# FFN chunk loop: new PSUM bank assignment for the four down-projection slabs, with earlier release of the next chunk's up-projection

A Trainium2 kernel in raw Bass, reviewed for correctness before it was run.

## The reference

~~~python
import functools
import jax, jax.numpy as jnp
from jax import lax
import numpy as np
D_MODEL = 2048
BATCH = 1
SEQ = 256
DEPTH = 1
DEC_BATCH = 8
DEC_SEQ = 8
PAST_LEN = 1024
PAGE_SIZE = 128
N_HEADS = 16
QK_NOPE = 128
QK_ROPE = 64
QK_DIM = QK_NOPE + QK_ROPE
V_DIM = 128
KV_LORA = 512
ROPE_BASE = 10000.0
ATTN_SCALE = QK_DIM ** -0.5
Q_BLOCK = 128
POOL_WINDOWS = (2, 4, 8, 16)
N_POOL_GROUPS = len(POOL_WINDOWS)
POOL_WIDTH = D_MODEL // 2
POOL_GROUP = POOL_WIDTH // N_POOL_GROUPS
POOL_BUF = max(POOL_WINDOWS) - 1
D_FF = 5632
CONV_W = 3
EPS = 1e-6
Q_COLS = N_HEADS * QK_DIM
N_BRANCHES = 2
SPLITS = (Q_COLS, Q_COLS + KV_LORA, Q_COLS + KV_LORA + QK_ROPE, Q_COLS + KV_LORA + QK_ROPE + POOL_WIDTH)
IN_WIDTH = SPLITS[-1] + N_BRANCHES * D_MODEL
kernel_name = 'mla_pool_gated_hybrid_step'
def rmsnorm(x, g):
    xf = x.astype(jnp.float32)
    y = xf * lax.rsqrt(jnp.mean(xf * xf, axis=-1, keepdims=True) + EPS)
    return (y * g.astype(jnp.float32)).astype(x.dtype)
def rope(x, pos):
    half = QK_ROPE // 2
    inv = ROPE_BASE ** (-jnp.arange(half, dtype=jnp.float32) / half)
    ang = pos[:, None] * inv[None, :]
    shape = (1, pos.shape[0]) + (1,) * (x.ndim - 3) + (half,)
    c = jnp.cos(ang).reshape(shape)
    s = jnp.sin(ang).reshape(shape)
    xf = x.astype(jnp.float32)
    x1, x2 = xf[..., :half], xf[..., half:]
    return jnp.concatenate([x1 * c - x2 * s, x1 * s + x2 * c], axis=-1).astype(x.dtype)
def mla_prompt(q_nope, q_rope, c_kv, k_rope, w_uk, w_uv):
    B, S = q_nope.shape[:2]
    k_nope = jnp.einsum('bsr,rhd->bshd', c_kv, w_uk)
    v = jnp.einsum('bsr,rhd->bshd', c_kv, w_uv)
    nb = S // Q_BLOCK
    qn_b = q_nope.reshape(B, nb, Q_BLOCK, N_HEADS, QK_NOPE).transpose(1, 0, 2, 3, 4)
    qr_b = q_rope.reshape(B, nb, Q_BLOCK, N_HEADS, QK_ROPE).transpose(1, 0, 2, 3, 4)
    kpos = jnp.arange(S)
    def one_block(args):
        i, qn, qr = args
        s = (jnp.einsum('bqhd,bkhd->bhqk', qn, k_nope)
             + jnp.einsum('bqhr,bkr->bhqk', qr, k_rope)).astype(jnp.float32) * ATTN_SCALE
        qpos = i * Q_BLOCK + jnp.arange(Q_BLOCK)
        mask = kpos[None, :] <= qpos[:, None]
        s = jnp.where(mask[None, None], s, -jnp.inf)
        p = jax.nn.softmax(s, axis=-1).astype(v.dtype)
        return jnp.einsum('bhqk,bkhd->bqhd', p, v)
    o = lax.map(one_block, (jnp.arange(nb), qn_b, qr_b))
    return o.transpose(1, 0, 2, 3, 4).reshape(B, S, N_HEADS, V_DIM)
def mla_sample(q_nope, q_rope, c_new, kr_new, w_uk, w_uv, cache_c, cache_kr, page_table):
    T = q_nope.shape[1]
    n_past = page_table.shape[1] * PAGE_SIZE
    lpos = jnp.arange(n_past + T)
    tpos = n_past + jnp.arange(T)
    mask = lpos[None, :] <= tpos[:, None]
    def one_seq(args):
        qn, qr, cn, krn, pages = args
        c_all = jnp.concatenate([cache_c[pages].reshape(n_past, KV_LORA), cn.astype(cache_c.dtype)], axis=0)
        kr_all = jnp.concatenate([cache_kr[pages].reshape(n_past, QK_ROPE), krn.astype(cache_kr.dtype)], axis=0)
        q_lat = jnp.einsum('thd,rhd->thr', qn, w_uk)
        s = (jnp.einsum('thr,lr->htl', q_lat, c_all)
             + jnp.einsum('thr,lr->htl', qr, kr_all)).astype(jnp.float32) * ATTN_SCALE
        s = jnp.where(mask[None], s, -jnp.inf)
        p = jax.nn.softmax(s, axis=-1).astype(c_all.dtype)
        o_lat = jnp.einsum('htl,lr->thr', p, c_all)
        return jnp.einsum('thr,rhd->thd', o_lat, w_uv)
    return lax.map(one_seq, (q_nope, q_rope, c_new, kr_new, page_table))
def pool_mix(u, buf, pos0, w_pool_group, pool_scale):
    B, T, C = u.shape
    ext = jnp.concatenate([buf.astype(u.dtype), u], axis=1)
    cs = jnp.cumsum(ext.astype(jnp.float32), axis=1)
    cs = jnp.concatenate([jnp.zeros((B, 1, C), jnp.float32), cs], axis=1)
    end = cs[:, POOL_BUF + 1:]
    pos = pos0 + jnp.arange(T, dtype=jnp.float32)
    outs = []
    for g, w in enumerate(POOL_WINDOWS):
        sl = slice(g * POOL_GROUP, (g + 1) * POOL_GROUP)
        start = cs[:, POOL_BUF + 1 - w: POOL_BUF + 1 - w + T, sl]
        cnt = jnp.minimum(pos + 1.0, float(w))[None, :, None]
        outs.append((end[..., sl] - start) / cnt - u[..., sl].astype(jnp.float32))
    pooled = jnp.stack(outs, axis=2).astype(u.dtype)
    y = jnp.einsum('btgc,gcd->btgd', pooled, w_pool_group).reshape(B, T, C) * pool_scale
    return y, ext[:, -POOL_BUF:]
def conv_ffn(h, buf, w_up, conv_w, conv_b, w_down):
    T = h.shape[1]
    z = h @ w_up
    a, v = z[..., :D_FF], z[..., D_FF:]
    ext = jnp.concatenate([buf.astype(a.dtype), a], axis=1)
    conv = conv_b
    for k in range(CONV_W):
        conv = conv + conv_w[k] * ext[:, k:k + T]
    hid = jax.nn.silu(conv) * v
    return hid @ w_down, ext[:, -(CONV_W - 1):]
def trunk_layer(x, pos0, attend, pool_buf, conv_buf, norm_attn_g, w_in, b_gates, kv_norm_g, w_uk, w_uv,
                w_attn_out, w_pool_group, pool_scale, w_pool_out, w_o, norm_ffn_g, w_up, conv_w, conv_b, w_down):
    B, S, _ = x.shape
    h = rmsnorm(x, norm_attn_g)
    z = h @ w_in
    q, c_kv, k_rope, u_pool, z_gate = jnp.split(z, SPLITS, axis=-1)
    pos = pos0 + jnp.arange(S, dtype=jnp.float32)
    q = q.reshape(B, S, N_HEADS, QK_DIM)
    q_nope = q[..., :QK_NOPE]
    q_rope = rope(q[..., QK_NOPE:], pos)
    c_kv = rmsnorm(c_kv, kv_norm_g)
    k_rope = rope(k_rope, pos)
    o_attn = attend(q_nope, q_rope, c_kv, k_rope, w_uk, w_uv).reshape(B, S, N_HEADS * V_DIM)
    o_pool, new_pool = pool_mix(u_pool, pool_buf, pos0, w_pool_group, pool_scale)
    gates = jax.nn.sigmoid((z_gate.reshape(B, S, N_BRANCHES, D_MODEL) + b_gates).astype(jnp.float32)).astype(x.dtype)
    merged = gates[:, :, 0] * (o_attn @ w_attn_out) + gates[:, :, 1] * (o_pool @ w_pool_out)
    x = x + merged @ w_o
    f, new_conv = conv_ffn(rmsnorm(x, norm_ffn_g), conv_buf, w_up, conv_w, conv_b, w_down)
    x = x + f
    return x, c_kv, k_rope, new_pool, new_conv
def setup_inputs(seed: int = 0) -> dict:
    key = jax.random.key(seed)
    ks = jax.random.split(key, 32)
    f32 = jnp.float32
    def nrm(k, shape, scale):
        return jax.random.normal(k, shape, f32) * scale
    n_pages = PAST_LEN // PAGE_SIZE
    n_used = DEC_BATCH * n_pages
    n_phys = (n_used * 5) // 4
    page_table = jax.random.permutation(ks[0], n_phys)[:n_used].reshape(DEC_BATCH, n_pages).astype(jnp.int32)
    L = DEPTH
    return {
        'x_prompt': nrm(ks[1], (BATCH, SEQ, D_MODEL), 1.0),
        'x_sample': nrm(ks[2], (DEC_BATCH, DEC_SEQ, D_MODEL), 1.0),
        'cache_kv_latent': nrm(ks[3], (L, n_phys, PAGE_SIZE, KV_LORA), 1.0),
        'cache_k_rope': nrm(ks[4], (L, n_phys, PAGE_SIZE, QK_ROPE), 1.0),
        'page_table': page_table,
        'state_pool': nrm(ks[5], (L, DEC_BATCH, POOL_BUF, POOL_WIDTH), 1.0),
        'state_conv': nrm(ks[6], (L, DEC_BATCH, CONV_W - 1, D_FF), 1.0),
        'norm_attn_g': 1.0 + nrm(ks[7], (L, D_MODEL), 0.02),
        'w_in': nrm(ks[8], (L, D_MODEL, IN_WIDTH), D_MODEL ** -0.5),
        'b_gates': nrm(ks[9], (L, N_BRANCHES, D_MODEL), 0.02),
        'kv_norm_g': 1.0 + nrm(ks[10], (L, KV_LORA), 0.02),
        'w_uk': nrm(ks[11], (L, KV_LORA, N_HEADS, QK_NOPE), KV_LORA ** -0.5),
        'w_uv': nrm(ks[12], (L, KV_LORA, N_HEADS, V_DIM), KV_LORA ** -0.5),
        'w_attn_out': nrm(ks[13], (L, N_HEADS * V_DIM, D_MODEL), (N_HEADS * V_DIM) ** -0.5),
        'w_pool_group': nrm(ks[14], (L, N_POOL_GROUPS, POOL_GROUP, POOL_GROUP), POOL_GROUP ** -0.5),
        'pool_scale': 1.0 + nrm(ks[15], (L, POOL_WIDTH), 0.02),
        'w_pool_out': nrm(ks[16], (L, POOL_WIDTH, D_MODEL), POOL_WIDTH ** -0.5),
        'w_o': nrm(ks[17], (L, D_MODEL, D_MODEL), D_MODEL ** -0.5),
        'norm_ffn_g': 1.0 + nrm(ks[18], (L, D_MODEL), 0.02),
        'w_up': nrm(ks[19], (L, D_MODEL, 2 * D_FF), D_MODEL ** -0.5),
        'conv_w': nrm(ks[20], (L, CONV_W, D_FF), CONV_W ** -0.5),
        'conv_b': nrm(ks[21], (L, D_FF), 0.02),
        'w_down': nrm(ks[22], (L, D_FF, D_MODEL), D_FF ** -0.5),
        'norm_final_g': 1.0 + nrm(ks[23], (D_MODEL,), 0.02),
    }
def reference(x_prompt, x_sample, cache_kv_latent, cache_k_rope, page_table, state_pool, state_conv,
              norm_attn_g, w_in, b_gates, kv_norm_g, w_uk, w_uv, w_attn_out, w_pool_group, pool_scale,
              w_pool_out, w_o, norm_ffn_g, w_up, conv_w, conv_b, w_down, norm_final_g):
    yp, ys = x_prompt, x_sample
    n_past = page_table.shape[1] * PAGE_SIZE
    kvp, krp, kvs, krs, plp, pls, cvp, cvs = [], [], [], [], [], [], [], []
    for l in range(DEPTH):
        lw = (norm_attn_g[l], w_in[l], b_gates[l], kv_norm_g[l], w_uk[l], w_uv[l], w_attn_out[l],
              w_pool_group[l], pool_scale[l], w_pool_out[l], w_o[l], norm_ffn_g[l], w_up[l], conv_w[l],
              conv_b[l], w_down[l])
        B = yp.shape[0]
        pool0 = jnp.zeros((B, POOL_BUF, POOL_WIDTH), yp.dtype)
        conv0 = jnp.zeros((B, CONV_W - 1, D_FF), yp.dtype)
        yp, c_p, r_p, pool_p, conv_p = trunk_layer(yp, 0, mla_prompt, pool0, conv0, *lw)
        attend_s = functools.partial(mla_sample, cache_c=cache_kv_latent[l], cache_kr=cache_k_rope[l],
                                     page_table=page_table)
        ys, c_s, r_s, pool_s, conv_s = trunk_layer(ys, n_past, attend_s, state_pool[l], state_conv[l], *lw)
        kvp.append(c_p); krp.append(r_p); kvs.append(c_s); krs.append(r_s)
        plp.append(pool_p); pls.append(pool_s); cvp.append(conv_p); cvs.append(conv_s)
    y_prompt = rmsnorm(yp, norm_final_g)
    y_sample = rmsnorm(ys, norm_final_g)
    return (y_prompt, y_sample, jnp.stack(kvp), jnp.stack(krp), jnp.stack(kvs), jnp.stack(krs),
            jnp.stack(plp), jnp.stack(pls), jnp.stack(cvp), jnp.stack(cvs))
_drawn_inputs = setup_inputs
def setup_inputs(seed=0):
    import zlib
    import numpy as np
    out = dict(_drawn_inputs(seed))
    spreads = {}
    factors = {'cache_k_rope': 3.878,
     'norm_attn_g': 2.82,
     'b_gates': 8.0,
     'kv_norm_g': 7.349,
     'pool_scale': 6.017,
     'norm_ffn_g': 8.12,
     'conv_b': 20.312,
     'norm_final_g': 23.846}
    for name, (base, spread) in spreads.items():
        noise = np.random.default_rng([zlib.crc32(name.encode()), seed]).standard_normal(out[name].shape)
        drawn = base * np.exp(spread * noise) if base else spread * noise
        out[name] = __import__('jax').numpy.asarray(drawn.astype(out[name].dtype))
    for name, factor in factors.items():
        out[name] = (out[name] * factor).astype(out[name].dtype)
    return out
~~~

## The kernel before

This version passed the check below.

Parts that the change does not touch are left out, as marked.

~~~python
from contextlib import ExitStack
import concourse.bass as bass
from concourse import mybir
F32 = mybir.dt.float32
F32R = mybir.dt.float32r
I32 = mybir.dt.int32
ACT = mybir.ActivationFunctionType
ALU = mybir.AluOpType
AX = mybir.AxisListType
P = 128
D, NP, NB, NT = 2048, 256, 8, 8
NS = NB * NT
T = NP + NS
KD = D // P
H, DN, DR, DV, R = 16, 128, 64, 128, 512
RT = R // P
PAST, PAGE = 1024, 128
NPG = PAST // PAGE
PW, BUF = 1024, 15
PT_ = PW // P
FF, CW = 5632, 3
FT = FF // P
SCALE = float(DN + DR) ** -0.5
EPS = 1e-6
NEG = -1e30
SLAB = 16 * P
PSEG, SSEG = BUF + NP, BUF + NT
PEXT = PSEG + NB * SSEG
CPS, CSS = CW - 1 + NP, CW - 1 + NT
CEXT = CPS + NB * CSS
FPC = 4
NCH = FT // FPC
ORDER = [("ckv", 4), ("pool", 8), ("q_rope", 8), ("krope_group", 2), ("gate_b", 16), ("pool_out", 8),
# ... lines 34 to 36 left out
NSLAB = 0
# ... lines 38 to 40 left out
GS = G0["sample"]
NDENSE = NSLAB - 2 * NB
QUAD = NPG // 2
TCOL = R + DR
def dense_index(g):
    return g if g < GS else g - 2 * NB
def split_index(g):
    return g - (4 if g > G0["ukt"] else 0) - (4 if g > G0["uv2"] else 0)
def raw_index(g):
    return dense_index(g) - (2 if g >= G0["ukt"] + 4 else 0) - (2 if g >= G0["uv2"] + 4 else 0)
NWHOLE = G0["ffn"] - split_index(G0["ffn"])
VEC = {}
NVEC = 0
# ... lines 54 to 57 left out
CST = {}
NCST = 0
# ... lines 60 to 63 left out
def program(nc, slabs, x, vecs, consts, cache_t, cache, pages, pool_hist, conv_hist,
# ... lines 65 to 67 left out
    def region(nbytes):
        at = place[0]
        place[0] += nbytes + (-nbytes) % 64
        assert place[0] <= nc.sbuf_usable_end, place
        return at
    def sb(name, shape, dt=F32, at=None):
        n = 4
        for d in shape[1:]:
            n *= d
        return nc.alloc_sbuf_tensor_at(name, shape, dt, offset=region(n) if at is None else at)
    with ExitStack() as ctx:
        def sem(name):
            return ctx.enter_context(nc.semaphore(name))
# ... lines 81 to 99 left out
        TB = KD * T * 4
# ... lines 101 to 142 left out
        c32 = sb("c32", [P, RT, T])
        kr = sb("kr", [P, T])
        c_hi = sb("c_hi", [P, RT, T], F32R, at=ch_reg)
        c_lo = sb("c_lo", [P, RT, T], F32R, at=ch_reg + RT * T * 4)
        m32 = sb("m32", [P, 2, T], at=ch_reg)
        mt = sb("m_tmp", [P, 2, T], at=ch_reg + 4096)
        qr = sb("qr", [P, 8, T], at=qr_reg)
        sp_ = sb("s_probs", [P, PAST + NT], at=qr_reg)
        spt = sb("spt", [P, PAST], at=qr_reg + 4160)
        sptn = sb("s_ptn", [NT, P], at=qr_reg + 4160 + 4096)
        qsw = sb("q_swap", [P, 2, T], at=left)
        qr_s = sb("qr_s", [DR, NB, NT, H], at=left)
        h2_hi = sb("h2_hi", [P, KD, T], F32R, at=r1)
        h2_lo = sb("h2_lo", [P, KD, T], F32R, at=r1 + TB)
        hid_hi = sb("hid_hi", [P, FPC, T], F32R, at=a_reg)
        hid_lo = sb("hid_lo", [P, FPC, T], F32R, at=a_reg + FPC * T * 4)
        aext = sb("aext", [P, 2, CEXT], at=a_reg + 2 * FPC * T * 4)
        cv = sb("cv", [P, 3, CEXT], at=a_reg + 13312)
        silu = sb("silu", [P, 2, CEXT], at=b_reg)
        hid32 = sb("hid32", [P, 2, T], at=b_reg + 4096)
        chist = sb("chist", [P, FT, NB, CW - 1], at=b_reg + 8192)
        cstate = sb("cstate", [P, FT, 1 + NB, CW - 1], at=b_reg + 12288)
        ps = ctx.enter_context(nc.psum_tensor("ps", [P, 8, 512], F32))
        def col(name, i):
            return vec[:, VEC[name] + i:VEC[name] + i + 1]
        def const(name, n=None):
            return cst[:, CST[name]:CST[name] + n]
        ident, ones = const("ident", P), const("ones", P)
        x_in = [sem(f"x_in{i}") for i in range(4)]
        vec_in, hist_in, again_in, chist_in = (sem(n) for n in ("vec_in", "hist_in", "again_in", "chist_in"))
        acc_step = [sem(f"acc_step{i}") for i in range(4)]
        raw_full = [sem("raw_full0"), sem("raw_full1")]
        hi_ready, lo_ready = sem("hi_ready"), sem("lo_ready")
        slab_used, slab_taken = sem("slab_used"), sem("slab_taken")
        sq_done, sum_done, norm, h_32, h_hi_r, h_lo_r = ([sem(f"{n}{i}") for i in range(4)] for n in
                                                         ("sq_done", "sum_done", "norm", "h_32", "h_hi_r", "h_lo_r"))
        u_zero, u_hist, st_done = sem("u_zero"), sem("u_hist"), sem("st_done")
        pool_step, pooled_r, pool_hi, pool_lo = (sem(n) for n in ("pool_step", "pooled_r", "pool_hi", "pool_lo"))
        op_32, op_hi_r, op_lo_r = sem("op_32"), sem("op_hi_r"), sem("op_lo_r")
        kr_copied, kr_step, kr_ready = sem("kr_copied"), sem("kr_step"), sem("kr_ready")
        qr_copied, qr_step, qr_ready = sem("qr_copied"), sem("qr_step"), sem("qr_ready")
        sc_done, sc_masked, mx_done, ex_done, rc_done, pn_done, pt_done, pt_taken, pv_done, ohi_done, olo_done = (
            sem("p_" + n) for n in ("sc_done", "sc_masked", "mx_done", "ex_done", "rc_done", "pn_done", "pt_done",
                                    "pt_taken", "pv_done", "ohi_done", "olo_done"))
        qrs_ready, cn_done, cn_taken = sem("qrs_ready"), sem("cn_done"), sem("cn_taken")
        t_full = [sem("t_full0"), sem("t_full1")]
        c_full, c_used = [sem("c_full0"), sem("c_full1")], sem("c_used")
        (ss_done, sn_done, sx_step, sx_done, sr_step, spn_done, spt_done, spt_act, spt_dve, spv_done, sl_done,
         ql_hi_r, ql_lo_r) = (
            sem("s_" + n) for n in ("ss_done", "sn_done", "sx_step", "sx_done", "sr_step", "spn_done", "spt_done",
                                    "spt_act", "spt_dve", "spv_done", "sl_done", "ql_hi_r", "ql_lo_r"))
        om_hi = sem("om_hi")
        whole_full = [sem("whole_full0"), sem("whole_full1")]
        mg_step, mg_32, mg_hi, mg_lo = sem("mg_step"), sem("mg_32"), sem("mg_hi"), sem("mg_lo")
        ah_ready, a_ready, cv_step, silu_r, hd_32, hd_hi, hd_lo = (
            sem("f_" + n) for n in ("ah_ready", "a_ready", "cv_step", "silu_r", "hd_32",
                                    "hd_hi", "hd_lo"))
        a_zero, cs_done, dn_done, dn_taken = sem("f_a_zero"), sem("f_cs_done"), sem("f_dn_done"), sem("f_dn_taken")
        y_step, out_sem = sem("y_step"), sem("out_sem")
        def page_halves(w, q):
            return (w[q][:, :].rearrange("p (a c) -> p a c", a=QUAD),
                    t_raw[q][:, :].rearrange("p (a c) -> p a c", a=QUAD)[:, :, 0:R])
        block = ctx.enter_context(nc.Block())
        @block.sync
        def _(sp):
            for c in range(4):
                sp.dma_start(xT[:, 4 * c:4 * c + 4, :], x[:, 4 * c:4 * c + 4, :]).then_inc(x_in[c], 16)
            sp.dma_start(raw[0], slabs[0]).then_inc(raw_full[0], 16)
            sp.dma_start(vec[:, :], vecs).then_inc(vec_in, 16)
            sp.dma_start(cst[:, :], consts).then_inc(vec_in, 16)
            sp.dma_start(page_sb[:, :], pages).then_inc(vec_in, 16)
            sp.dma_start(raw[1], slabs[1]).then_inc(raw_full[1], 16)
            sp.dma_start(hist[:, :, :], pool_hist).then_inc(hist_in, 16)
            def stream(g0, g1):
                d0 = dense_index(g0)
                with sp.Fori(d0 // 2, (d0 + g1 - g0) // 2) as i:
                    for s in range(2):
                        sp.wait_ge(lo_ready, i * 2 + (split_index(g0) - d0 + s - 1))
                        sp.dma_start(raw[s], slabs[i * 2 + s]).then_inc(raw_full[s], 16)
            stream(2, G0["ukt"])
            def pages_of(b, q):
                first = b * NPG + q * QUAD
                return nc.values_load_multi_w_load_instructions(
                    page_sb[0:1, first:first + QUAD], engines=(mybir.EngineType.SP,), min_val=0, max_val=n_phys - 1)[1]
            def whole_slabs(name, free):
                for q in range(2):
                    sp.wait_ge(slab_used, free + q + 1)
                    sp.dma_start(whole[2 + q], slabs[dense_index(G0[name] + 2 + q)]).then_inc(whole_full[q], 16)
            def into_raw(g):
                sp.dma_start(raw[g % 2], slabs[dense_index(g)]).then_inc(raw_full[g % 2], 16)
            def by_latent(b, q):
                pages4 = pages_of(b, q)
                for j in range(QUAD):
                    sp.dma_start(t_raw[q][:, j * TCOL:(j + 1) * TCOL],
                                 cache_t[bass.ds(pages4[j], 1)].rearrange("a p c -> (a p) c")).then_inc(t_full[q], 16)
            def by_token(b, q):
                if b:
                    sp.wait_ge(c_used, 2 * (b - 1) + q + 1)
                else:
                    sp.wait_ge(slab_used, G0["ukt"])
                pages4 = pages_of(b, q)
                for j in range(QUAD):
                    sp.dma_start(c_raw[q][:, j * R:(j + 1) * R],
                                 cache[bass.ds(pages4[j], 1)].rearrange("a p c -> (a p) c")).then_inc(c_full[q], 16)
            for q in range(2):
                sp.wait_ge(lo_ready, G0["ukt"] + q - 1)
                into_raw(G0["ukt"] + q)
            whole_slabs("ukt", G0["ukt"] - 2)
            for q in range(2):
                by_token(0, q)
            for q in range(2):
                sp.wait_ge(slab_used, G0["ukt"] + q + 1)
                by_latent(0, q)
            for i in range(-1, NB):
                for q in range(2):
                    if i + 2 <= NB:
                        sp.wait_ge(lo_ready, split_index(GS + 2 * (i + 1) + q) + 1)
                    if i + 2 < NB:
                        by_latent(i + 2, q)
# ... lines 262 to 280 left out
        def _(pool):
# ... lines 282 to 303 left out
            for odd in range(2):
                pool.wait_ge(u_hist, 3) if odd == 0 else pool.wait_ge(qrs_ready, 1)
                for j in range(8):
                    last = nc.gpsimd.tensor_copy(qr_s[:, :, :, 2 * j + odd], qr[64 * odd:64 * odd + 64, j, NP:T]
# ... lines 308 to 339 left out
        def _(act):
            def copy(out, in_):
                return nc.scalar.activation(out, in_, ACT.Copy)
            def split(g):
                if 0 <= g - GS < 2 * NB:
                    act.wait_ge(t_full[g % 2], 64 * ((g - GS) // 2 + 1))
                    copy(*page_halves(w_hi, g % 2)).then_inc(hi_ready, 1)
                else:
                    act.wait_ge(raw_full[g % 2], 16 * (raw_index(g) // 2 + 1))
                    copy(w_hi[g % 2][:, :], raw[g % 2]).then_inc(hi_ready, 1)
# ... lines 350 to 402 left out
            def gate(buf, bias):
                def take(i, s):
                    k = i * 2 + s
                    nc.scalar.activation(buf[:, bass.ds(k, 1), :].rearrange("p a t -> p (a t)"), ps[:, s, 0:T],
                                         ACT.Sigmoid, bias=vec[:, bass.ds(i * 2 + (s + VEC[bias]), 1)]
                                         ).then_inc(slab_taken, 1)
                return take
            def take_rope(i, s):
                j = i * 2 + s
# ... lines 412 to 461 left out
            for i in range(H + 3):
                if i < H:
                    act.wait_ge(mx_done, 2 * (i + 1))
                    for q in range(2):
                        c0, c1 = (0, P) if q == 0 else (P, 3 * P)
                        nc.scalar.activation(sm[:, i % 3, c0:c1], sm[:, i % 3, c0:c1], ACT.Exp,
                                             bias=nmx[:, 2 * i + q:2 * i + q + 1],
# ... lines 469 to 545 left out
            def chunk(c, last_chunk):
                for l in range(12):
# ... lines 548 to 557 left out
                    if last_chunk and l >= 8:
                        for k in range(4 * (l - 8), 4 * (l - 8) + 4):
                            act.wait_ge(dn_taken, 16 * NCH + k + 1)
                            square(3, x1, k)
                    if l < 8 and not s:
                        act.wait_ge(ah_ready, c * FPC + (f + 1))
                        bank = 2 * (f % 2)
                        copy(aext[:, f % 2, CW - 1:CPS], ps[:, bank, 0:NP])
                        copy(aext[:, f % 2, CPS:].rearrange("p (b t) -> p b t", b=NB)[:, :, CW - 1:],
                             ps[:, bank, NP:T].rearrange("p (b t) -> p b t", b=NB)).then_inc(a_ready, 1)
                        act.wait_ge(cv_step, c * 3 * FPC + 3 * (f + 1))
                        nc.scalar.activation(silu[:, f % 2, CW - 1:], cv[:, 2, CW - 1:], ACT.Silu,
# ... lines 570 to 575 left out
        def _(dve):
            def tt(out, a, b, op):
                return nc.vector.tensor_tensor(out, a, b, op)
            def lo_of(s):
                tt(w_lo[s][:, :], raw[s], w_hi[s][:, :], ALU.subtract).then_inc(lo_ready, 1)
            def split(g):
                dve.wait_ge(hi_ready, split_index(g) + 1)
                if 0 <= g - GS < 2 * NB:
# ... lines 584 to 588 left out
                    tt(out, src, page_halves(w_hi, g % 2)[0], ALU.subtract).then_inc(lo_ready, 1)
                else:
                    lo_of(g % 2)
            def acc_start(n):
                nc.vector.memset(na[:, :], 0.0).then_inc(acc_step[n], 1)
            def acc_add(n, k):
                dve.wait_ge(sq_done[n], k + 1)
                dve.wait_ge(acc_step[n], k + 1)
                tile = sq[:, k, :] if isinstance(k, int) else sq[:, bass.ds(k, 1), :].rearrange("p a t -> p (a t)")
                tt(na[:, :], na[:, :], tile, ALU.add).then_inc(acc_step[n], 1)
            def steps(name, take):
# ... lines 600 to 736 left out
            for i in range(H + 4):
                if i < H:
# ... lines 739 to 745 left out
                    for q in range(2):
                        c0, c1 = (0, P) if q == 0 else (P, 3 * P)
                        nc.vector.tensor_reduce(nmx[:, 2 * i + q:2 * i + q + 1], sm[:, i % 3, c0:c1], AX.X, ALU.max,
                                                negate=True).then_inc(mx_done, 1)
                if 1 <= i < H + 1:
# ... lines 751 to 754 left out
                    for q in range(2):
                        c0, c1 = (0, P) if q == 0 else (P, 3 * P)
                        nc.vector.tensor_scalar(sm[:, h % 3, c0:c1], sm[:, h % 3, c0:c1],
                                                rinv[:, 2 * h + q:2 * h + q + 1], None, ALU.mult).then_inc(pn_done, 1)
# ... lines 759 to 783 left out
                        split(GS + 2 * (i + 1) + 1)
                    dve.wait_ge(sx_done, 2 * (i + 1))
                    tt(ssum[:, i, 2:3], ssum[:, i, 0:1], ssum[:, i, 1:2], ALU.add).then_inc(sr_step, 1)
                    dve.wait_ge(sr_step, 2 * i + 1)
                    nc.vector.reciprocal(ssum[:, i, 3:4], ssum[:, i, 2:3]).then_inc(sr_step, 1)
                    dve.wait_ge(sr_step, 2 * i + 2)
                    nc.vector.tensor_scalar(sp_[:, :], sp_[:, :], ssum[:, i, 3:4], None, ALU.mult).then_inc(spn_done, 1)
            nc.vector.memset(nmx[:, 0:1], 0.0).then_inc(slab_taken, 2 * NB)
            for j in range(4):
                g = G0["uv2"] + j
                dve.wait_ge(om_hi, j + 1)
                tt(o_lo[:, 4 * j:4 * j + 4, NP:T], ps[:, g % 2, 0:4 * NS].rearrange("p (h t) -> p h t", h=4),
                   o_hi[:, 4 * j:4 * j + 4, NP:T], ALU.subtract).then_inc(slab_taken, 1)
                if j >= 2:
                    split(G0["attn_out"] + j - 2)
            def take_merged(i, s):
                k = i * 2 + s
                dve.wait_ge(slab_used, i * 2 + (G0["attn_out"] + s + 1))
                tt(mt[:, s, :], ps[:, s, 0:T], gate_a[:, bass.ds(k, 1), :].rearrange("p a t -> p (a t)"), ALU.mult
                   ).then_inc(slab_taken, 1)
                dve.wait_ge(slab_taken, i * 2 + (G0["attn_out"] + s + 1))
                tt(m32[:, s, :], mt[:, s, :], gate_b[:, bass.ds(k, 1), :].rearrange("p a t -> p (a t)"), ALU.add
                   ).then_inc(mg_32, 1)
                dve.wait_ge(mg_hi, i * 2 + (s + 1))
                tt(m_lo[:, bass.ds(k, 1), :].rearrange("p a t -> p (a t)"), m32[:, s, :],
                   m_hi[:, bass.ds(k, 1), :].rearrange("p a t -> p (a t)"), ALU.subtract).then_inc(mg_lo, 1)
            steps("attn_out", take_merged)
            dve.wait_ge(again_in, 16)
            def take_o(i, s):
                k = i * 2 + s
                dve.wait_ge(slab_used, i * 2 + (G0["w_o"] + s + 1))
                tt(x1[:, bass.ds(k, 1), :].rearrange("p a t -> p (a t)"), ps[:, s, 0:T],
                   x_again[:, bass.ds(k, 1), :].rearrange("p a t -> p (a t)"), ALU.add).then_inc(slab_taken, 1)
                acc_add(2, k)
            acc_start(2)
            steps("w_o", take_o)
            rsqrt(2, D)
            normed(2, sq, x1, "g_ffn", KD, h_32[2])
            nc.vector.memset(nmx[:, 1:2], 0.0).then_inc(dn_taken, 16)
            def chunk(c, last_chunk):
                for l in range(12):
                    s = l % 2
                    f = l // 2
                    g = c * 12 + (G0["ffn"] + l)
                    if l < 8 and s:
                        vb = 2 * (f % 2) + 1
                        dve.wait_ge(slab_used, g + 1)
                        dve.wait_ge(silu_r, c * FPC + (f + 1))
                        nc.vector.tensor_tensor(hid32[:, f % 2, 0:NP], ps[:, vb, 0:NP], silu[:, f % 2, CW - 1:CPS],
                                                ALU.mult)
                        tt(hid32[:, f % 2, NP:T].rearrange("p (b t) -> p b t", b=NB),
                           ps[:, vb, NP:T].rearrange("p (b t) -> p b t", b=NB),
                           silu[:, f % 2, CPS:].rearrange("p (b t) -> p b t", b=NB)[:, :, CW - 1:],
                           ALU.mult).then_inc(hd_32, 1)
                        dve.wait_ge(hd_32, c * FPC + (f + 1))
                        dve.wait_ge(hd_hi, c * FPC + (f + 1))
                        tt(hid_lo[:, f, :], hid32[:, f % 2, :], hid_hi[:, f, :], ALU.subtract).then_inc(hd_lo, 1)
                    if l >= 8:
                        for n in range(4):
                            bank = 4 * (1 - s) + n
                            k = 4 * (l - 8) + n
                            if n < 3:
                                dve.wait_ge(dn_done, c * 12 + (3 * (l - 8) + n + 1))
                            else:
                                dve.wait_ge(slab_used, g + 1)
                            tt(x1[:, k, :], ps[:, bank, 0:T], x1[:, k, :], ALU.add).then_inc(dn_taken, 1)
                        if last_chunk:
                            for k in range(4 * (l - 8), 4 * (l - 8) + 4):
                                acc_add(3, k)
                    if not (last_chunk and l >= 10):
                        dve.wait_ge(hi_ready, g + (3 - NWHOLE))
                        lo_of(s)
                    if l < 8 and not s:
                        dve.wait_ge(a_ready, c * FPC + (f + 1))
                        dve.wait_ge(ah_ready, c * FPC + (f + 1))
                        a = aext[:, f % 2, :]
                        for j in range(CW):
                            w = vec[:, bass.ds(c * FPC + (VEC["conv_w"] + j * FT + f), 1)]
                            src = a[:, j:CEXT - (CW - 1 - j)]
                            dst = cv[:, j, CW - 1:]
                            if j == 0:
                                nc.vector.tensor_scalar(dst, src, w, None, ALU.mult).then_inc(cv_step, 1)
                            else:
                                dve.wait_ge(cv_step, c * 3 * FPC + (3 * f + j))
                                nc.vector.scalar_tensor_tensor(out=dst, in0=src, scalar=w, in1=cv[:, j - 1, CW - 1:],
                                                               op0=ALU.mult, op1=ALU.add).then_inc(cv_step, 1)
            with dve.Fori(0, NCH - 1) as c:
                chunk(c, False)
            acc_start(3)
            chunk(NCH - 1, True)
            rsqrt(3, D)
            for k in range(KD):
                nc.vector.scalar_tensor_tensor(out=x1[:, k, :], in0=x1[:, k, :], scalar=col("g_fin", k),
                                               in1=rstd[:, :], op0=ALU.mult, op1=ALU.mult).then_inc(y_step, 1)
        @block.tensor
        def _(pe):
            def mm(out, a, b, start, stop, **kw):
                return nc.tensor.matmul(out, a, b, start=start, stop=stop, **kw)
            def blk(w, n, m=1):
                return w[:, n * P:(n + m) * P]
            def slab(s, g, outs, per_out=False, before=None, free=True, whole_before=0):
                pe.wait_ge(hi_ready, g + (1 - whole_before))
                if free:
                    pe.wait_ge(slab_taken, g - 1)
                if per_out:
                    pe.wait_ge(lo_ready, g + (1 - whole_before))
                def high(out, terms):
                    for k, (w, hi, lo) in enumerate(terms):
                        if before is not None:
                            before(k)
                        mm(out, w(w_hi[s]), hi, k == 0, False)
                        mm(out, w(w_hi[s]), lo, False, False)
                def low(out, terms):
                    for k, (w, hi, lo) in enumerate(terms):
                        last = mm(out, w(w_lo[s]), hi, False, k == len(terms) - 1)
                    return last
                if per_out:
                    for out, terms in outs:
                        high(out, terms)
                        last = low(out, terms)
                else:
                    for out, terms in outs:
                        high(out, terms)
# ... lines 907 to 910 left out
            def wb(n, m=1):
                return lambda w: blk(w, n, m)
            def dense(s, hi, lo):
                return [(ps[:, s, 0:T], [(wb(k), hi[:, k, :], lo[:, k, :]) for k in range(KD)])]
            def group(name, outs_of, before=None, **kw):
                g0 = G0[name]
                kw["whole_before"] = g0 - split_index(g0)
                if before is not None:
                    slab(0, g0, outs_of(0), before=before, **kw)
                    slab(1, g0 + 1, outs_of(1), **kw)
                with pe.Fori(0 if before is None else 1, dict(ORDER)[name] // 2) as i:
                    for s in range(2):
                        slab(s, i * 2 + (g0 + s), outs_of(s), **kw)
# ... lines 924 to 928 left out
            def wait_h(n):
                def before(k):
                    pe.wait_ge(h_hi_r[n], k + 1)
                    pe.wait_ge(h_lo_r[n], k + 1)
                return before
            slab(0, 0, dense(0, h_hi, h_lo), before=wait_h(0), free=False)
            slab(1, 1, dense(1, h_hi, h_lo), free=False)
# ... lines 936 to 1017 left out
            for b in range(NB):
                if b < 4:
                    pe.wait_ge(olo_done, H)
                else:
                    pe.wait_ge(cn_taken, b - 3)
                for r in range(RT):
# ... lines 1024 to 1027 left out
            def slab_ready(g, j, nth):
                if j < 2:
                    pe.wait_ge(raw_full[j], 16 * (raw_index(g) // 2 + 1))
                else:
                    pe.wait_ge(whole_full[j % 2], 16 * nth)
                pe.wait_ge(slab_taken, g - 1)
# ... lines 1034 to 1069 left out
                last.then_inc(c_used, 1)
            for i in range(NB + 1):
                b = i - 1
                if i < NB:
                    if i >= 2:
                        pe.wait_ge(sx_done, 2 * (i - 1))
                    score(i, 0)
                if i:
                    pe.wait_ge(spn_done, b + 1)
                    for pg in range(NPG):
                        nc.tensor.transpose(ps[:, 4 + pg // 4, (pg % 4) * P:(pg % 4 + 1) * P],
                                            sp_[:, pg * P:pg * P + P], ident)
                    nc.tensor.transpose(ps[0:NT, 7, P:2 * P], sp_[:, PAST:PAST + NT], ident).then_inc(spt_done, 1)
                if i < NB:
                    score(i, 1)
                    out = ps[:, 7, 0:NT]
                    if i:
                        pe.wait_ge(spt_act, i)
                    t0 = NP + NT * i
                    for r in range(RT):
                        mm(out, qlat[:, i, r, :], c32[:, r, t0:t0 + NT], r == 0, False)
                    mm(out, qr_s[0:DR, i, :, :].rearrange("p t h -> p (t h)"), kr[0:DR, t0:t0 + NT], False, True
                       ).then_inc(ss_done, 1)
                if i:
                    pe.wait_ge(spt_act, b + 1)
                    pe.wait_ge(spt_dve, b + 1)
                    if b:
                        pe.wait_ge(sl_done, b)
                    values(b, 0)
                    values(b, 1)
                    for r in range(RT):
                        last = mm(ps[:, 6, r * P:r * P + P], cnew[:, b, r * P:r * P + P], sptn[:, :], False,
                                  r == RT - 1, skip_group_check=True)
                    last.then_inc(spv_done, 1)
            pe.wait_ge(sl_done, NB)
            for j in range(4):
                g = G0["uv2"] + j
                slab_ready(g, j, 2)
                for hh in range(4):
                    for r in range(RT):
                        last = mm(ps[:, g % 2, hh * NS:(hh + 1) * NS].rearrange("p (b t) -> p b t", b=NB),
                                  blk(whole[j], 4 * r + hh), ola[:, :, r, (4 * j + hh) * NT:(4 * j + hh + 1) * NT],
                                  r == 0, r == RT - 1)
                last.then_inc(slab_used, 1)
            group("attn_out", lambda s: dense(s, o_hi, o_lo),
                  before=lambda k: pe.wait_ge(slab_taken, G0["uv2"] + k // 4 + 1))
            group("w_o", lambda s: dense(s, m_hi, m_lo), before=lambda k: pe.wait_ge(mg_lo, k + 1))
            sum_squares(2, KD)
            pe.wait_ge(norm[2], 1)
            pe.wait_ge(dn_taken, 16)
            with pe.Fori(0, NCH) as c:
                for l in range(8):
                    s, f = l % 2, l // 2
                    if s == 0:
                        if f >= 2:
                            pe.wait_ge(a_ready, c * FPC + (f - 1))
                    elif f >= 2:
                        pe.wait_ge(hd_32, c * FPC + (f - 1))
                    if l == 0:
                        pe.wait_ge(dn_taken, c * 16 + 16)
                    slab(s, c * 12 + (G0["ffn"] + l),
                         [(ps[:, 2 * (f % 2) + s, 0:T], [(wb(k), h2_hi[:, k, :], h2_lo[:, k, :]) for k in range(KD)])],
                         free=False, before=wait_h(2) if l == 0 else None, whole_before=NWHOLE)
                for d in range(4):
                    s = d % 2
                    g = c * 12 + (G0["ffn"] + 8 + d)
                    pe.wait_ge(hi_ready, g + (1 - NWHOLE))
                    pe.wait_ge(lo_ready, g + (1 - NWHOLE))
                    banks = [4 * (1 - s) + n for n in range(4)]
                    order = ([(n, k) for k in range(FPC) for n in range(4)] if d == 0 else
                             [(n, k) for n in range(4) for k in range(FPC)])
                    for n, k in order:
                        if d == 0 and n == 0:
                            pe.wait_ge(hd_hi, c * FPC + (k + 1))
                            pe.wait_ge(hd_lo, c * FPC + (k + 1))
                        if d >= 2 and k == 0:
                            pe.wait_ge(dn_taken, c * 16 + (16 + 4 * (d - 2) + n + 1))
                        out = ps[:, banks[n], 0:T]
                        w = 4 * n + k
                        mm(out, blk(w_hi[s], w), hid_hi[:, k, :], k == 0, False)
                        mm(out, blk(w_hi[s], w), hid_lo[:, k, :], False, False)
                        last = mm(out, blk(w_lo[s], w), hid_hi[:, k, :], False, k == FPC - 1)
                        if k == FPC - 1:
                            last.then_inc(dn_done if n < 3 else slab_used, 1)
            sum_squares(3, KD)
def _tables():
    import numpy as np
    t = np.zeros((P, NCST), np.float32)
    half = DR // 2
    inv = (np.float32(10000.0) ** (-np.arange(half, dtype=np.float32) / np.float32(half))).astype(np.float32)
    pos = np.concatenate([np.arange(NP), np.tile(PAST + np.arange(NT), NB)]).astype(np.float32)
    ang = (pos[None, :] * inv[:, None]).astype(np.float32).astype(np.float64)
    t[:, CST["cos"]:CST["cos"] + T] = np.tile(np.cos(ang), (4, 1))
    t[:, CST["sin"]:CST["sin"] + T] = np.concatenate([-np.sin(ang), np.sin(ang)] * 2)
    tri = np.where(np.arange(P)[None, :] <= np.arange(P)[:, None], 0.0, NEG)
    t[:, CST["mask"]:CST["mask"] + P] = tri
    t[:, CST["mask"] + 2 * P:CST["mask"] + 3 * P] = tri
    t[:, CST["mask_new"]:CST["mask_new"] + NT] = np.where(np.arange(NT)[None, :] <= (np.arange(P) // H)[:, None],
                                                          0.0, NEG)
    t[:, CST["inv_cnt"]:CST["inv_cnt"] + BUF] = 1.0 / np.arange(1, BUF + 1)
    t[:, CST["ident"]:CST["ident"] + P] = np.eye(P)
    t[:, CST["ones"]:CST["ones"] + P] = 1.0
    return t
def _slabs(w_in, w_uk, w_uv, w_attn_out, w_pool_group, w_pool_out, w_o, w_up, w_down):
    import numpy as np
    out = np.empty((NDENSE, P, 16, P), np.float32)
    def put(name, blocks, off=0):
        g = dense_index(G0[name]) + off
        out[g:g + len(blocks)] = blocks.transpose(0, 2, 1, 3)
    def tiles(w):
        return w.reshape(w.shape[0] // P, P, w.shape[1] // P, P).transpose(2, 0, 1, 3)
    qc = H * (DN + DR)
    q = w_in[:, :qc].reshape(D, H, DN + DR)
    put("q_nope", tiles(q[:, :, :DN].reshape(D, H * DN)))
    put("q_rope", tiles(q[:, :, DN:].reshape(D, H * DR)))
    put("ckv", tiles(w_in[:, qc:qc + R]))
    k = w_in[:, qc + R:qc + R + DR]
    put("krope_group", tiles(np.concatenate([k, k], 1)))
    c = qc + R + DR
    put("pool", tiles(w_in[:, c:c + PW]))
    put("gate_a", tiles(w_in[:, c + PW:c + PW + D]))
    put("gate_b", tiles(w_in[:, c + PW + D:]))
    g = w_pool_group.reshape(4, 2, P, 2, P).transpose(0, 3, 1, 2, 4)
    put("krope_group", g.reshape(1, 16, P, P), 1)
    put("pool_out", tiles(w_pool_out).reshape(8, 16, P, P))
    uk = w_uk.reshape(RT, P, 4, 4, DN)
    put("uk", uk.transpose(2, 3, 0, 1, 4).reshape(4, 16, P, P))
    put("ukt", uk.transpose(2, 3, 0, 4, 1).reshape(4, 16, P, P))
# ... lines 1198 to 1204 left out
    put("ffn", np.concatenate([up, down], 1).reshape(NCH * 12, 16, P, P))
    return out.reshape(NDENSE, P, SLAB)
def kernel(x_prompt, x_sample, cache_kv_latent, cache_k_rope, page_table, state_pool, state_conv, norm_attn_g, w_in,
           b_gates, kv_norm_g, w_uk, w_uv, w_attn_out, w_pool_group, pool_scale, w_pool_out, w_o, norm_ffn_g, w_up,
# ... lines 1209 to 1212 left out
    def arr(a):
        return np.asarray(a)
    def cols(*vs):
        return np.concatenate([arr(v).reshape(-1, P).T for v in vs], 1)
    nc = bacc.Bacc("TRN2", target_bir_lowering=False, num_devices=1, dynamic_dma_scratch_size=1024)
    xx = np.concatenate([arr(x_prompt).reshape(NP, D), arr(x_sample).reshape(NS, D)])
# ... lines 1219 to 1235 left out
    aps = [nc.dram_tensor("in_" + n, a.shape, mybir.dt.from_np(a.dtype), kind="ExternalInput").ap()
# ... lines 1237 to 1239 left out
    aps += [nc.dram_tensor("out_" + n, s, F32, kind="ExternalOutput").ap() for n, s in shapes.items()]
# ... lines 1241 to 1246 left out
    conv = r["out_conv"].transpose(2, 3, 1, 0).reshape(1 + NB, CW - 1, FF)
    return (yy[:NP].reshape(1, NP, D), yy[NP:].reshape(NB, NT, D),
            kv[:NP].reshape(1, 1, NP, R), kr[:NP].reshape(1, 1, NP, DR),
            kv[NP:].reshape(1, NB, NT, R), kr[NP:].reshape(1, NB, NT, DR),
# ... lines 1251 to 1253 left out
~~~

## The change

The change lets the tensor engine start the next FFN chunk's up-projection while the vector engine is still adding the last down-projection results into `x1`. A helper, `down_bank`, puts only down slab 1 in banks 0–3 and the other three in banks 4–7. Banks 0–3 are therefore free once slabs 0 and 1 have been taken. The wait before the first up slab drops to eight takes of the previous chunk, and the wait for all sixteen moves to down slab 0, which is the first to need banks 4–7 again.

~~~diff
--- before.py
+++ after.py
@@ -198,8 +198,10 @@
             sem("f_" + n) for n in ("ah_ready", "a_ready", "cv_step", "silu_r", "hd_32",
                                     "hd_hi", "hd_lo"))
         a_zero, cs_done, dn_done, dn_taken = sem("f_a_zero"), sem("f_cs_done"), sem("f_dn_done"), sem("f_dn_taken")
         y_step, out_sem = sem("y_step"), sem("out_sem")
+        def down_bank(d, n):
+            return n if d == 1 else 4 + n
         def page_halves(w, q):
             return (w[q][:, :].rearrange("p (a c) -> p a c", a=QUAD),
                     t_raw[q][:, :].rearrange("p (a c) -> p a c", a=QUAD)[:, :, 0:R])
         block = ctx.enter_context(nc.Block())
@@ -839,9 +841,9 @@
                         dve.wait_ge(hd_hi, c * FPC + (f + 1))
                         tt(hid_lo[:, f, :], hid32[:, f % 2, :], hid_hi[:, f, :], ALU.subtract).then_inc(hd_lo, 1)
                     if l >= 8:
                         for n in range(4):
-                            bank = 4 * (1 - s) + n
+                            bank = down_bank(l - 8, n)
                             k = 4 * (l - 8) + n
                             if n < 3:
                                 dve.wait_ge(dn_done, c * 12 + (3 * (l - 8) + n + 1))
                             else:
@@ -1125,18 +1127,20 @@
                             pe.wait_ge(a_ready, c * FPC + (f - 1))
                     elif f >= 2:
                         pe.wait_ge(hd_32, c * FPC + (f - 1))
                     if l == 0:
-                        pe.wait_ge(dn_taken, c * 16 + 16)
+                        pe.wait_ge(dn_taken, c * 16 + 8)
                     slab(s, c * 12 + (G0["ffn"] + l),
                          [(ps[:, 2 * (f % 2) + s, 0:T], [(wb(k), h2_hi[:, k, :], h2_lo[:, k, :]) for k in range(KD)])],
                          free=False, before=wait_h(2) if l == 0 else None, whole_before=NWHOLE)
                 for d in range(4):
                     s = d % 2
                     g = c * 12 + (G0["ffn"] + 8 + d)
                     pe.wait_ge(hi_ready, g + (1 - NWHOLE))
                     pe.wait_ge(lo_ready, g + (1 - NWHOLE))
-                    banks = [4 * (1 - s) + n for n in range(4)]
+                    banks = [down_bank(d, n) for n in range(4)]
+                    if d == 0:
+                        pe.wait_ge(dn_taken, c * 16 + 16)
                     order = ([(n, k) for k in range(FPC) for n in range(4)] if d == 0 else
                              [(n, k) for n in range(4) for k in range(FPC)])
                     for n, k in order:
                         if d == 0 and n == 0:
~~~

## The check

The check is the build for the chip, then a run in the instruction-level simulator with its race detector on. The run must end, and the outputs must be finite and agree with the reference within bounds. The ways it can end:

A. it passes
B. a data race: two accesses to the same memory (SBUF, PSUM or DRAM) that nothing orders, a PSUM bank conflict among them
C. a semaphore race: a wait that different increments can meet, or an increment or clear that is not ordered with a wait and can change what the wait sees
D. deadlock or hang: instructions wait on each other for ever, whether the build finds the cycle, the simulator stops, or the run times out
E. NaN or inf turns up in an output or on the way
F. wrong values: finite, but they differ from the reference by more than the check allows
G. a read of memory that was never written or still holds another tile's data, or an access out of bounds
H. the build refuses the kernel: no space, an operand or instruction that the hardware rules do not allow, or a check of the builder such as low-precision accumulation
I. the chip stops the program with an error

## The review, before the run

**Bank map.** Before the change, `4 * (1 - s) + n` alternated: d=0 in 4–7, d=1 in 0–3, d=2 in 4–7, d=3 in 0–3. With `return n if d == 1 else 4 + n`, d=3 moves to 4–7. The two users, PE's `banks` and DVE's `bank = down_bank(l - 8, n)`, agree, so each take reads the bank its slab wrote.

**dn_taken counts.** The base is 16, from the memset. Each chunk adds 16, all from DVE in program order. In chunk c, the takes of d=0 bring the value to 16c+17..20, d=1 to 16c+21..24, d=2 to 16c+25..28 and d=3 to 16c+29..32.

**Up slabs at l=0.** `pe.wait_ge(dn_taken, c * 16 + 8)` means d=0 and d=1 of the previous chunk are taken. Up slabs use banks `2 * (f % 2) + s`, which is 0–3, and only d=1 used those. Safe. For c=0 the memset already satisfies the wait.

**d=0.** `pe.wait_ge(dn_taken, c * 16 + 16)` covers every take of the previous chunk before banks 4–7 are written. Safe.

**d=1.** It writes banks 0–3 after the up slabs. Their readers are ordered through `hd_32` and `hd_hi`, and d=0 already waits on `hd_hi` up to the fourth f. Safe, and unchanged.

**d=2.** It writes bank 4+n after `c * 16 + (16 + 4 * (d - 2) + n + 1)` = 16c+17+n, which is d=0's take of that same bank. Safe.

**d=3, the least trusted place.** The same unchanged line gives 16c+21+n, which is d=1's take of bank n. The bank now written is 4+n, last written by d=2 and read by DVE at the take that brings the value to 16c+25+n. The wait is four too low. In chunk 0, n=0, PE may proceed at 21, while DVE's read of bank 4 for d=2 is the increment to 25.

Other edges that might order the two accesses:
- `lo_ready` for slab l=11: DVE runs `lo_of(s)` at l=9, after d=1's takes and before d=2's takes at l=10. It does not cover them.
- `hi_ready` for slab l=11: DVE itself waits for that copy at l=9 (`g + (3 - NWHOLE)`), so the copy cannot depend on the l=10 takes.
- `dn_done` and `slab_used` run from PE to DVE. They order the read after d=2's write, not before d=3's overwrite.

DVE's `tt(x1[:, k, :], ps[:, bank, 0:T], ...)` for d=2 and PE's first matmul of d=3 into that bank are therefore unordered.

In ordinary chunks, timing may hide this, because PE does n=1..3 of d=2 while DVE takes n=0. In the last chunk it is tighter. At l=9 DVE also does four `acc_add`s that wait on ACT, then the `lo_of` that releases d=3. Its next work is the take of bank 4, just as PE may start overwriting that bank. The Trainium skill's PSUM page says the hardware does not arbitrate a TensorE write against a VectorE read of one bank and quadrant. A detector that follows ordering should report this already in chunk 0.

**hid_hi / hid_lo reuse.** The next chunk's writes follow `slab_used` of up slab l=1, which PE issues after d=3's matmuls. Safe with the earlier l=0 start.

**Final `sum_squares(3, KD)`.** Its squares wait for the `dn_taken` values of all x1 columns, so all takes come first.

**Deadlock.** The new waits are on takes of earlier slabs, whose matmuls precede them on PE. No cycle.

**Semaphore race.** `dn_taken` has one producer in order. None found.

**Shapes, dtypes, numerics.** Bank indices stay within 0–7, and the start flags and order of sums are unchanged. No new uninitialised read.

**Repair.** For d=3 wait for `c * 16 + 16 + 8 + n + 1`; d=2 keeps its value.

Chances: A 7%, B 87%, C 2%, D 1%, E 0.5%, F 1.5%, G 0.5%, H 0.3%, I 0.2%.

Forecast: B.

## The result

The version failed with a data race.

~~~text
PsumBankConflict: PSUM bank conflict (core 0): PE WRITE(ps) and the earlier DVE READ(ps) both use PSUM bank 4, partitions 0-31, and nothing orders them: the earlier instruction is DVE instruction #654 and engine PE is only synchronized with DVE instructions through #653. Two engines may not access one 2048-byte PSUM bank within the same 32-partition quadrant at the same time, reads included and whether or not their bytes overlap (here partitions 0-127 on DVE and 0-127 on PE): the bank is one single-ported RAM per partition and the hardware does not arbitrate. On trn2 the NEFF runs to completion and NRT reports TRAINIUM_NC_ERROR_TYPE_PSUM_COLLISION (NRT_EXEC_COMPLETED_WITH_ERR, code 1004), a colliding read can return corrupted data and a colliding Activation or DVE write is mostly dropped; measured for every pairing of a PE write, an Activation read or write and a DVE read or write in one block, clean across quadrants and across banks. Order the two with a semaphore wait, or put them on different banks. (neuron-cc's scheduler fences such pairs, in a pass concourse does not run; Tile serializes the accesses to each PSUM bank.)
Prior Instruction I-4640 : DVE TensorTensor wait:S[f_dn_done]>=R[DVE_tmp_4637] out=[dt.float32@x1_99_set+2560:[[5120, 128], [1, 320]]] in=[dt.float32@ps_set+2048:[[4096, 128], [1, 320]], dt.float32@x1_99_set+2560:[[5120, 128], [1, 320]]] op=AluOpType.add  update:S[f_dn_taken]++1
Current Instruction I-8602 :  PE Matmult wait:S[f_dn_taken]>=R[PE_tmp_8599] out=[dt.float32@ps_set+2048:[[4096, 128], [1, 320]]] in=[dt.float32r@hid_hi_119_set:[[1280, 128], [1, 320]], dt.float32r@w_hi1_52_set:[[2048, 128], [1, 128]]] start_tensor_calc=True stop_tensor_calc=False tile_size=(128, 128) tile_position=(0, 0) 
~~~

## The repair

A later version passed the same check. Against the failing version:

~~~diff
--- before.py
+++ after.py
@@ -1141,19 +1141,19 @@
                     if d == 0:
                         pe.wait_ge(dn_taken, c * 16 + 16)
                     order = ([(n, k) for k in range(FPC) for n in range(4)] if d == 0 else
                              [(n, k) for n in range(4) for k in range(FPC)])
                     for n, k in order:
                         if d == 0 and n == 0:
                             pe.wait_ge(hd_hi, c * FPC + (k + 1))
                             pe.wait_ge(hd_lo, c * FPC + (k + 1))
                         if d >= 2 and k == 0:
-                            pe.wait_ge(dn_taken, c * 16 + (16 + 4 * (d - 2) + n + 1))
+                            pe.wait_ge(dn_taken, c * 16 + (16 + 8 * (d - 2) + n + 1))
                         out = ps[:, banks[n], 0:T]
                         w = 4 * n + k
                         mm(out, blk(w_hi[s], w), hid_hi[:, k, :], k == 0, False)
                         mm(out, blk(w_hi[s], w), hid_lo[:, k, :], False, False)
                         last = mm(out, blk(w_lo[s], w), hid_hi[:, k, :], False, k == FPC - 1)
                         if k == FPC - 1:
                             last.then_inc(dn_done if n < 3 else slab_used, 1)
             sum_squares(3, KD)
 def _tables():
~~~

## Why

The diff gave down slab 3 a new bank set and left one wait that depends on that set unchanged.

Before the change, slabs 0 to 3 used banks 4–7, 0–3, 4–7 and 0–3. Each slab from 2 on reused the banks of the slab two before it. The line `pe.wait_ge(dn_taken, c * 16 + (16 + 4 * (d - 2) + n + 1))` encodes that distance: slab 2 waits for slab 0's take and slab 3 for slab 1's. With `return n if d == 1 else 4 + n`, slab 3 moves to banks 4–7. Their previous user is now slab 2.

`dn_taken` starts at 16 from the memset, and DVE adds 16 per chunk in program order. In chunk c, slab 1's takes bring it to 16c+21..24 and slab 2's to 16c+25..28. For d = 3 the line still yields 16c+21+n. Bank 4+n is free only at 16c+25+n, so the wait is four too low for every n and c.

The message fits this exactly:
- **DVE read.** It starts at element 2048 of `ps`, which is bank 4. Its `x1` offset is 2560 = 8 × 320, so k = 8, which is `l` = 10 and n = 0: slab 2's first take.
- **PE write.** It starts bank 4 with `w_hi1`, so s = 1, at weight offset 0, so n = 0 and k = 0. Of the two odd slabs only slab 3 uses bank 4. Its wait is on `f_dn_taken`.
- **The gap.** PE is synchronized through DVE #653 and the read is #654. In code order the DVE operation just before slab 2's first take is `lo_of(s)` at `l` = 9. It releases the low half of slab 3's weights, which PE awaits through `lo_ready`. So by code order #653 should be that subtraction, though the message does not print it: PE's knowledge of DVE ends one instruction short.

The DVE wait compares with a register, while in the last chunk `c` is a Python number. The reported read therefore belongs to the `dve.Fori` body. The message does not name the trip, but counted in code order DVE #654 falls in the first.

The repair changes `4 * (d - 2)` to `8 * (d - 2)`. For d = 2 the term is still zero, so slab 2 keeps waiting for slab 0's take of the same bank. For d = 3 the value becomes 16c+25+n, slab 2's take of bank 4+n. PE then starts each bank only after DVE has read it. This cures the fault: it supplies the missing order on the same bank, and also for n = 1..3, which the message does not reach. The later version passed, and the new wait closes no cycle, because slab 2's takes depend on slab 2's matmuls, which precede slab 3 on PE.

The two `dn_taken` waits that the diff does change have no part in the failure. `c * 16 + 8` before the up-projection covers slab 1's takes of the previous chunk, the only down slab in banks 0–3. `c * 16 + 16` before slab 0 covers all takes of the previous chunk. Both are the same in the later version, which passed.

The run does not settle whether values would have come out wrong, since the check stopped at the unordered pair it reported. How close in time the two accesses came is also not shown.

## On a chip

It could do harm on a chip whenever the accesses overlap in time: the Trainium skill's PSUM page says the hardware does not arbitrate a TensorE write against a VectorE read of one bank and quadrant, raises a collision error with status 1004, and that colliding readers mostly get wrong data. Independently of a collision, the code lets slab 3's `start` matmul overwrite bank 4+n before DVE has added slab 2's result to `x1`. How often the timing lets this happen was not run on a chip.

## The review in hindsight

The review was right on the letter, the slab, the bank and the missing amount. The deciding step was to evaluate the unchanged wait for d = 3 under the new map: "The wait is four too low." It then looked for other edges and found that `lo_of(s)` at `l` = 9 comes "after d=1's takes and before d=2's takes at l=10". That fits the boundary the tool reports between DVE #653 and #654.

The claim that a detector should report it "already in chunk 0" is borne out: counted in code order, DVE #654 is slab 2's first take in chunk 0. Changing the one wait was enough for the later version to pass.

## What to carry to other kernels

When a change remaps which bank a pass uses, recompute for every pass who used that bank last, and check every wait that encodes the old reuse distance, including lines the diff does not touch. Here a wait two slabs back was right for alternating banks and four takes short once two consecutive slabs shared them. Put numbers on the counter at each take, then check whether another semaphore, such as the one for the weights, happens to cover the gap.
